# A change to a kernel

A Trainium2 kernel in Tile. Each change is traced through the code before it is run; then its result is given, and at the end why.

## The inputs

From the reference program:

~~~python
D_MODEL = 1024
BATCH = 1
SEQ = 256
DEPTH = 2
PLE_DIM = 256
HEAD_DIM = 128
MIX_WIDTH = D_MODEL
N_HEADS_A = MIX_WIDTH // (2 * HEAD_DIM)
A_QK_DIM = HEAD_DIM // 2
A_V_DIM = HEAD_DIM
N_HEADS_B = MIX_WIDTH // (2 * HEAD_DIM)
N_HEADS_C = MIX_WIDTH // HEAD_DIM
ROPE_THETA = 500000.0
ROPE_FRACTION = 4
QBLK = 128
DILATED_PATTERNS = ((128, 1), (512, 4), (2048, 16))
FORGET_BIAS_INIT = 2.0
RMS_EPS = 1e-6
N_EVEN = (DEPTH + 1) // 2
N_ODD = DEPTH // 2
A_QK_WIDTH = N_HEADS_A * 2 * A_QK_DIM
A_V_WIDTH = N_HEADS_A * A_V_DIM
B_WIDTH = N_HEADS_B * HEAD_DIM
EVEN_IN = 2 * A_QK_WIDTH + A_V_WIDTH + 3 * B_WIDTH + N_HEADS_B + MIX_WIDTH
ODD_IN = 4 * MIX_WIDTH
GRID_W = 64
CTX_LEN = 256
HEAD_DIM_2 = 64
A_HEADS = (D_MODEL // HEAD_DIM_2) // 2
A_KV_HEADS = 2
A_WIDTH = A_HEADS * HEAD_DIM_2
B_HEADS = (D_MODEL // HEAD_DIM_2) // 2
B_WIDTH_2 = B_HEADS * HEAD_DIM_2
DECAY_LORA = 64
ICLR_LORA = 64
GATE_LORA = 128
C_HEADS = D_MODEL // HEAD_DIM_2
C_KV_HEADS = 4
def setup_inputs(seed=0):
    out = dict(first_inputs(seed))
    for name, value in second_inputs(seed + 1).items():
        if name != "x":
            out[name + "_2"] = value
    return out
def setup_inputs(seed=0):
    import zlib
    import numpy as np
    out = dict(_drawn_inputs(seed))
    spreads = {}
    factors = {'norm_g': 4.308,
     'b_forget': 64.0,
     'qn_a': 8.0,
     'kn_a': 8.0,
     'qn_b': 8.0,
     'kn_b': 8.0,
     'lam_q1': 8.0,
     'lam_q2': 2.767,
     'subln_g': 8.0,
     'qn_c': 8.0,
     'kn_c': 8.0,
     'b_mod_2': 11.476,
     'q_gain_2': 64.0,
     'k_gain_2': 64.0,
     'rwkv_w2_2': 5.659,
     'rwkv_a0_2': 3.381,
     'rwkv_a2_2': 2.744,
     'rwkv_k_k_2': 64.0,
     'rwkv_k_a_2': 59.576,
     'rwkv_gn_w_2': 64.0,
     'rwkv_gn_b_2': 64.0,
     'sink_2': 177.449,
     'ctx_2': 5.187,
     'c_ctx_2': 5.608,
     'ffn_in_2': 4.73,
     'ffn_out_2': 4.756,
     'rwkv_r_k_2': 8.0,
     'odd_w_in_2': 8.0,
     'odd_w_out_2': 8.0}
    for name, (base, spread) in spreads.items():
        noise = np.random.default_rng([zlib.crc32(name.encode()), seed]).standard_normal(out[name].shape)
        drawn = base * np.exp(spread * noise) if base else spread * noise
        out[name] = __import__('jax').numpy.asarray(drawn.astype(out[name].dtype))
    for name, factor in factors.items():
        out[name] = (out[name] * factor).astype(out[name].dtype)
    return out
~~~

## The kernel

This version passes the check below. Parts that the changes do not touch are left out, as marked.

~~~python
import functools
import itertools
import math
from contextlib import ExitStack
import numpy as np
import concourse.bass as bass
import concourse.tile as tile
from concourse import mybir
from concourse._compat import with_exitstack
F32 = mybir.dt.float32
F32R = mybir.dt.float32r
AF = mybir.ActivationFunctionType
ALU = mybir.AluOpType
AX = mybir.AxisListType
PSUM = bass.MemoryType.PSUM
NEG = -1.0e30
NS = 4
# ... lines 18 to 25 stand in the diff
WARM = 0
EN = 3
# ... lines 28 to 35 stand in the diff
        0.00027424818836152554, 5.3182982810540125e-05, 1.031338433676865e-05],
    16: [1.0, 0.44036662578582764, 0.193922758102417, 0.08539710938930511, 0.03760603442788124,
         0.016560440883040428, 0.007292666472494602, 0.0032114458736032248, 0.0014142137952148914,
         0.0006227726116776466, 0.00027424818836152554, 0.00012076977145625278, 5.3182982810540125e-05,
         2.3420014258590527e-05, 1.031338433676865e-05, 4.54167093266733e-06],
}
@with_exitstack
def kernel_body(ctx: ExitStack, tc: tile.TileContext, A: dict, out: bass.AP, taps=None):
    nc = tc.nc
    V, S, E = nc.vector, nc.scalar, nc.tensor
    taps = taps or {}
    cpool = ctx.enter_context(tc.tile_pool(name="cpool", bufs=1))
    sm = ctx.enter_context(tc.tile_pool(name="sm", bufs=3))
    uid = [0]
    def nm(s):
        uid[0] += 1
        return f"{s}_{uid[0]}"
    psum, pstack = {}, []
    def open_psum(**conf):
        cm = tc.tile_pool(name=nm("pp"), bufs=1, space=PSUM)
        pool = cm.__enter__()
        pstack.append(cm)
        for tag, n in conf.items():
            psum[tag] = (pool, n)
    def close_psum():
        pstack.pop().__exit__(None, None, None)
    def pst(tag):
        pool, n = psum[tag]
        return pool.tile([128, 512], F32, tag=tag, name=nm(tag), bufs=n)
    MAIN = dict(mm=3, sc=2, tr=1, po=1, wm=1)
    def small(n, tag="s"):
        return sm.tile([128, n], F32, tag=f"{tag}{n}", name=nm("s"))
    def const(name, pool=cpool, tag=None, queue=nc.sync):
        src = A[name]
        t = pool.tile(list(src.shape), F32, tag=tag or name, name=nm(name))
        queue.dma_start(out=t, in_=src)
        return t
    def tap(name, src):
        if name in taps:
            nc.sync.dma_start(out=taps[name], in_=src)
    def r32(ap):
        return ap.bitcast(F32)
    def f32r(ap):
        return ap.bitcast(F32R)
    def split(hi, lo, src):
        S.copy(out=hi, in_=src)
        V.tensor_tensor(out=lo, in0=src, in1=r32(hi), op=ALU.subtract)
# ... lines 83 to 86 left out
    def wload(src, whole=False, raw=None):
# ... lines 88 to 92 left out
        split(hi[:, :n], lo[:, :n], raw[:, :n])
        return (hi, lo, raw) if whole else (hi, lo)
    def mm3(ps, ah, al, bh, bl, first, last):
        E.matmul(out=ps, lhsT=ah, rhs=bh, start=first, stop=False)
        E.matmul(out=ps, lhsT=ah, rhs=bl, start=False, stop=False)
        E.matmul(out=ps, lhsT=al, rhs=bh, start=False, stop=last)
# ... lines 99 to 105 left out
    def stt(o, a, s, b, op0, op1):
        V.scalar_tensor_tensor(out=o, in0=a, scalar=s, in1=b, op0=op0, op1=op1)
    def rsq(o, src, mul, eps, post=None, tag="q"):
# ... lines 109 to 118 left out
        else:
            stt(o, r, post, t, ALU.mult, ALU.mult)
# ... lines 121 to 127 left out
    def open_x():
        nonlocal xres
        xpool[0] = tc.tile_pool(name=nm("xr"), bufs=1, side="right")
# ... lines 131 to 136 left out
    def open_half(i, width=512):
        cm = tc.tile_pool(name=nm("xp"), bufs=1, side="right")
# ... lines 139 to 147 left out
    def close_half(i):
        halves.pop(i).__exit__(None, None, None)
    wpool = [None] * 5
    def open_w():
        wpool[0] = tc.tile_pool(name=nm("wp"), bufs=1, side="right")
# ... lines 153 to 155 left out
    def open_wm(bufs=4):
        wpool[4] = bufs
        wpool[2] = tc.tile_pool(name=nm("wm"), bufs=1, side="right")
# ... lines 159 to 165 left out
    raws = []
    for k in range(0, 8, 2):
        nc.sync.dma_start(out=xres[:, k:k + 2, 0:256], in_=A["xT"][:, k:k + 2])
        if len(raws) < RW:
            raws.append(wraw(A["w_in_even"][4, k // 2]))
# ... lines 171 to 179 left out
        ps = pst(tag)
# ... lines 181 to 197 left out
        ps = pst("sc")
# ... lines 199 to 203 left out
    mods, mpool = {}, [None]
    md = ctx.enter_context(tc.tile_pool(name="md", bufs=1))
    def vectors(l):
        m = cpool.tile([128, 9, 8, 2], F32, tag=f"mod{l}", name=nm("mod"))
        mods[l] = m
        bm = md.tile([128, 72], F32, tag="bm", name=nm("bm"))
        nc.sync.dma_start(out=bm, in_=A["b_mod"][l])
        return m, bm
    def modulation_first():
        m, bm = vectors(0)
        cc = md.tile([128, 8, 2], F32, tag="cc", name=nm("cc"))
        nc.sync.dma_start(out=cc, in_=A["cvec"])
# ... lines 216 to 219 left out
        mods["bm"] = bm
        ps = pst("wm")
        for hf in range(2):
            for c in range(6):
                for g in range(2):
                    raw = wpool[3].tile([128, 4, 256], F32, tag="mraw", name=nm("raw"), bufs=wpool[4])
                    nc.sync.dma_start(out=raw.rearrange("p a b -> p (a b)"), in_=A["w_mod0"][6 * hf + c, g])
# ... lines 227 to 229 left out
                    if hf * c * g < 5:
                        yield
# ... lines 232 to 244 left out
        yield
    def modulation(l, rs):
        if l in mods:
            m, bm = mods[l], mods["bm"]
# ... lines 249 to 252 left out
        raws = []
        def load(n):
            if n < len(work):
                r, q, k = work[n]
                raw = wpool[3].tile([128, 1024], F32, tag="mraw", name=nm("raw"), bufs=wpool[4])
                nc.sync.dma_start(out=raw, in_=A["w_mod"][l, 3 * r + q, k])
                raws.append(raw)
        for n in range(MA):
            load(n)
        for n, (r, q, k) in enumerate(work):
# ... lines 263 to 268 left out
            raw = raws.pop(0)
            for v in range(nv):
# ... lines 271 to 273 left out
                else:
                    stt(acc[:, v], raw, c, acc[:, v], ALU.mult, ALU.add)
            if k == 7:
# ... lines 277 to 281 left out
                if q == 2:
                    yield
                    row = wpool[3].tile([128, 512], F32, tag="row", name=nm("row"), bufs=1)
                    p = slice(0, 64 * nv)
# ... lines 286 to 291 left out
                    for v in range(nv):
                        for hf in range(2):
                            h = slice(4 * hf, 4 * hf + 4)
# ... lines 295 to 298 left out
            yield
    stream = [iter(())]
    fills = [0, 0, 0]
    rate = list(FT)
    def fill(n=1):
        for _ in range(n):
            next(stream[0], None)
    def weave(*gens):
        live = [[iter(g), n] for g, n in gens]
        while live:
            for x in list(live):
                for _ in range(x[1]):
                    if next(x[0], x) is x:
                        live.remove(x)
                        break
    def merge(order, *gens):
        for i in order:
            next(gens[i], None)
            yield
        for g in gens:
            yield from g
    def drain():
        for _ in stream[0]:
            pass
    def rope_tables(pool, half):
# ... lines 324 to 326 left out
        nc.sync.dma_start(out=posi, in_=A["positions"])
# ... lines 328 to 330 left out
        for t in range(2):
# ... lines 332 to 334 left out
            for shift, add in ((0.25, math.pi / 2), (0.0, 0.0)):
# ... lines 336 to 343 left out
                stt(r, n, -c1, ang, ALU.mult, ALU.add)
                stt(r, n, -c2, r, ALU.mult, ALU.add)
                stt(r, n, -c3, r, ALU.mult, ALU.add)
# ... lines 347 to 354 left out
    def gain_tables(pool, gain, cs, half):
        d = gain.shape[-1]
        res = []
        for t in range(2):
            cos, sin = cs[t]
            C = pool.tile([128, d], F32, tag=nm("C"), name=nm("C"))
# ... lines 361 to 364 left out
            stt(Z[:, 0:half], gain[:, half:2 * half], -1.0, sin, ALU.mult, ALU.mult)
# ... lines 366 to 368 left out
    def first_norm(wk, l, hook=None):
        for k in range(8):
            g = ng[:, l, k:k + 1]
            S.activation(out=xh[k][:, 0:256], in_=xres[:, k, 0:256], func=AF.Copy, scale=g)
            stt(xl[k][:, 0:256], xres[:, k, 0:256], g, r32(xh[k][:, 0:256]), ALU.mult, ALU.subtract)
            if hook:
                hook(k)
        return sumsq(wk, slice(0, 256))
    def proj_tok(src, ntok, width=512, kper=2, tok0=0, pre=()):
        pss = [pst("mm" if t < 3 else "sc")[:, :width] for t in range(ntok)]
        for g in range(8 // kper):
# ... lines 380 to 382 left out
            for j in range(kper):
                k = g * kper + j
                for t in range(ntok):
                    sl = slice((tok0 + t) * 128, (tok0 + t + 1) * 128)
                    w = slice(j * width, (j + 1) * width)
                    mm3(pss[t], xh[k][:, sl], xl[k][:, sl], hi[:, w], lo[:, w], k == 0, k == 7)
        return pss
    def projections(w, seq, pre=()):
        for n, c in enumerate(seq):
            pss = proj_tok(w[c], 2, pre=pre)
            pre = [wload(w[seq[n + 1]][g]) for g in range(PRE)] if n + 1 < len(seq) else ()
            yield pss
    def qk_heads(wk, ps, rstd, G, rope, gain, post, dst):
# ... lines 396 to 408 left out
        if rope is not None:
            C, Z = rope
# ... lines 411 to 418 left out
        else:
            for g in range(G):
                stt(yg[:, g], xg[:, g], rs[:, g:g + 1], gain, ALU.mult, ALU.mult)
        transpose4(dst, [y[:, j * 128:(j + 1) * 128] for j in range(4)], lambda o, s: acopy(o, s.rearrange("p (j t) -> p j t", j=4)))
    def out_proj(*a, **k):
        for _ in out_steps(*a, **k):
            pass
    def out_steps(src, kt, mh, ml, evac, ahead=None, k0=0):
        for m in range(8):
# ... lines 428 to 433 left out
            for k in range(kt):
                w = slice(k * 128, (k + 1) * 128)
                mm3(ps[:, :n], hi[:, w], lo[:, w], mh[k], ml[k], k == 0, k == kt - 1)
            evac(m, ps[:, :n])
            yield
    def gate_out(o_sb, zs, hf):
        for q in range(2):
            def cp(_, s, q=q):
                hi, lo = (t[:, :, 256 + q * 128:384 + q * 128] for t in xb[hf])
                split(hi, lo, s.rearrange("p (j t) -> p j t", j=4))
            for hh in (0, 1):
                c = slice(hf * 512 + hh * 256, hf * 512 + hh * 256 + 256)
# ... lines 446 to 461 left out
        ps = pst("tr")
# ... lines 463 to 469 left out
    def even_layer(l):
        with tc.tile_pool(name=nm("ev"), bufs=1) as pk, tc.tile_pool(name=nm("evw"), bufs=2) as wk:
            pre = []
            def hook(k):
                n = k // 2
                if k % 2 and n < len(raws):
                    pre.append(wload(A["w_in_even"][4, n], raw=raws[n]))
# ... lines 477 to 479 left out
            def difference():
# ... lines 481 to 485 left out
                stt(lam[:, 0:1], le[:, 1:2], -1.0, le[:, 0:1], ALU.mult, ALU.add)
                ts(lam[:, 1:2], lam[:, 0:1], -1.0, -lam_init)
            w = A["w_in_even"]
# ... lines 489 to 491 left out
            def qk(c, G, rope, gain, post):
                dst = pk.tile([128, 4, 256], F32, tag=f"qk{c}", name=nm("qk"))
                pss = next(proj)
# ... lines 495 to 497 left out
            def vals(c):
                dst = pk.tile([128, 2, 512], F32, tag=f"v{c}", name=nm("v"))
                pss = next(proj)
# ... lines 501 to 512 left out
            for h in range(4):
                for q in range(2):
                    n = 128 * (q + 1)
                    pz = []
                    for j in range(2):
                        hb = slice(64 * j, 64 * j + 64)
# ... lines 519 to 526 left out
                    stt(pz[0][0][:, :n], pz[0][0][:, :n], r1, pz[1][0][:, :n], ALU.mult, ALU.add)
# ... lines 528 to 532 left out
                    pv(wk, pz[0][0], n, va, slice(h * 128, (h + 1) * 128), oA)
            wfh = pk.tile([128, 32], F32R, tag="wfh", name="wfh")
            wfl = pk.tile([128, 32], F32R, tag="wfl", name="wfl")
            split(wfh, wfl, wf)
            pf = pst("sc")
            for k in range(8):
                f = slice(4 * k, 4 * k + 4)
                mm3(pf[0:4, 0:256], wfh[:, f], wfl[:, f], xh[k][:, 0:256], xl[k][:, 0:256], k == 0, k == 7)
# ... lines 541 to 548 left out
            for t in range(2):
                stt(f[:, t], pft[:, 4 * t:4 * t + 4], rstd[:, t:t + 1], bfor, ALU.mult, ALU.add)
# ... lines 551 to 565 left out
            for hp in range(2):
# ... lines 567 to 570 left out
                for j in range(2):
                    h = 2 * hp + j
                    for q in range(2):
                        stt(biasB[:, q, h], pc[:, j * 256:(j + 1) * 256], cq[:, q, h:h + 1], cmask[:, q], ALU.add, ALU.add)
# ... lines 575 to 578 left out
            for h in range(4):
                for q in range(2):
                    o = o_sb[:, q, h * 128:(h + 1) * 128]
                    i = 2 * h + q
                    stt(o, o, ors[:, i:i + 1], subln, ALU.mult, ALU.mult)
            for h in range(4):
                for q in range(2):
# ... lines 586 to 593 left out
                    pv(wk, p, n, vb, slice(h * 128, (h + 1) * 128), oB)
            for c in range(2):
                pss = next(proj)
# ... lines 597 to 599 left out
            mix_out(A["w_out_even"])
    def odd_layer(l):
        with tc.tile_pool(name=nm("od"), bufs=1) as pk, tc.tile_pool(name=nm("odw"), bufs=2) as wk:
# ... lines 603 to 607 left out
            w = A["w_in_odd"]
# ... lines 609 to 611 left out
            for hf in range(2):
                vt = pk.tile([128, 2, 512], F32, tag=f"v{hf}", name=nm("v"))
                pss = next(proj)
# ... lines 615 to 617 left out
                for c, rope, post in ((hf, tq, 128 ** -0.5), (2 + hf, tk, None)):
                    dst = pk.tile([128, 4, 256], F32, tag=f"qk{c}", name=nm("qk"))
                    pss = next(proj)
# ... lines 621 to 623 left out
                for h in range(4):
                    for q in range(2):
# ... lines 626 to 634 left out
                        pv(wk, p, n, vt, slice(h * 128, (h + 1) * 128), oC)
            for c in range(2):
                pss = next(proj)
# ... lines 638 to 640 left out
            mix_out(A["w_out_odd"])
    def ple(l, en=None):
        with tc.tile_pool(name=nm("pl"), bufs=1) as pk, tc.tile_pool(name=nm("plw"), bufs=2) as wk:
            pT = pk.tile([128, 2, 256], F32, tag="pT", name=nm("pT"))
            nc.sync.dma_start(out=pT, in_=A["pT"][l])
            ph = pk.tile([128, 2, 256], F32R, tag="ph", name=nm("ph"))
            pl_ = pk.tile([128, 2, 256], F32R, tag="pl", name=nm("pl"))
            split(ph, pl_, pT)
            emb = pk.tile([128, 8, 256], F32, tag="emb", name=nm("emb"))
            for g in range(2):
                hi, lo = wload(A["w_ple"][l, g])
                for j in range(4):
                    ps = pst("mm")
                    for k in range(2):
                        w = slice((2 * j + k) * 128, (2 * j + k + 1) * 128)
                        mm3(ps[:, :256], hi[:, w], lo[:, w], ph[:, k], pl_[:, k], k == 0, k == 1)
                    vcopy(emb[:, 4 * g + j], ps[:, :256])
            for k in range(8):
                split(xh[k][:, 0:256], xl[k][:, 0:256], xres[:, k, 0:256])
# ... lines 660 to 663 left out
            def ev(m, ps):
                sg = wk.tile([128, 256], F32, tag="sg", name=nm("sg"))
                S.activation(out=sg, in_=ps, func=AF.Sigmoid)
                tt(sg, sg, emb[:, m], ALU.mult)
                tt(xres[:, m, 0:256], sg, xres[:, m, 0:256], ALU.add)
            out_proj(A["w_ple_gate"][l], 8, [a[:, 0:256] for a in xh], [a[:, 0:256] for a in xl], ev)
# ... lines 670 to 673 left out
    class Entry:
        def __init__(self, l, i, T, tags=("sc", "sc", "sc", "sc"), ahead=True):
            self.cm = tc.tile_pool(name=nm("en"), bufs=1, side="right")
# ... lines 677 to 685 left out
            vcopy(self.bz[:, :, 0:2], mods[l][:, i])
        def tile(self, tag, n, bufs=1):
            return (self.left or self.wk).tile([128, n], F32, tag=tag, name=nm(tag), bufs=bufs)
        def raw(self, k, vs):
            m, i = mods[self.l], self.i
            for v in vs:
                c, s = slice(v * 256, v * 256 + 256), m[:, i + 1, k, v:v + 1]
                S.activation(out=xh[k][:, c], in_=xres[:, k, c], func=AF.Copy, scale=s)
                stt(xl[k][:, c], xres[:, k, c], s, r32(xh[k][:, c]), ALU.mult, ALU.subtract)
            self.square(k, slice(vs[0] * 256, vs[-1] * 256 + 256))
# ... lines 696 to 704 left out
        def last(self, k):
            x = xres[:, k, 0:256]
            self.square(k, slice(0, 256))
# ... lines 708 to 725 left out
        def norm(self, k):
            m, i, T = mods[self.l], self.i, self.T
            x, y = self.tile("nx", 512, 2), self.tile("ny", 512, 2)
            tt(x[:, :T], xres[:, k, :T], (self.ps if k < EN else self.rb)[:, :T], ALU.mult)
            for v in range(T // 256):
                c = slice(v * 256, v * 256 + 256)
                S.activation(out=y[:, c], in_=x[:, c], func=AF.Identity, scale=m[:, i + 1, k, v:v + 1], bias=m[:, i, k, v:v + 1])
            split(xh[k][:, :T], xl[k][:, :T], y[:, :T])
        def norm_half(self, k, v):
            m, i, c = mods[self.l], self.i, slice(v * 256, v * 256 + 256)
            y, b = self.tile("ny", 256, 3), m[:, i, k, v:v + 1]
            stt(y, xres[:, k, c], m[:, i + 1, k, v:v + 1], self.ps[:, 0:256], ALU.mult, ALU.mult)
            S.activation(out=xh[k][:, c], in_=y, func=AF.Identity, bias=b)
            stt(xl[k][:, c], y, b, r32(xh[k][:, c]), ALU.add, ALU.subtract)
        def products(self, ws):
            T = self.T
            pss = [pst("mm")[:, :T] for _ in ws]
            for k in range(8):
                f = slice(k * 128, (k + 1) * 128)
                for ps, (hi, lo, raw) in zip(pss, ws):
                    mm3(ps, hi[:, f], lo[:, f], xh[k][:, :T], xl[k][:, :T], k == 0, k == 7)
                if k == KT:
                    self.total()
                if k == KB:
                    ps = pst(self.tags[1])
                    for n, w in enumerate(ws):
# ... lines 752 to 756 left out
                    acopy(row[:, :128 * len(ws)], ps[:, :128 * len(ws)])
# ... lines 758 to 760 left out
            for n in range(len(ws)):
                E.matmul(out=ps[:, 2 * n:2 * n + 2], lhsT=row[:, n * 128:(n + 1) * 128], rhs=msel[:, 0:2], start=True, stop=True)
            self.add = small(6, "bs")
            vcopy(self.add[:, :2 * len(ws)], ps[:, :2 * len(ws)])
# ... lines 765 to 776 left out
    for k in range(8):
        nc.sync.dma_start(out=xres[:, k, 256:512], in_=A["ctxT"][:, k])
# ... lines 779 to 782 left out
    def resid(l, i, T):
        m = mods[l]
        def ev(k, ps):
            for v in range(T // 256):
                c = slice(v * 256, v * 256 + 256)
                stt(xres[:, k, c], ps[:, c], m[:, i, k, v:v + 1], xres[:, k, c], ALU.mult, ALU.add)
        return ev
    def also(ev, en, n=8):
        def both(k, ps):
# ... lines 792 to 794 left out
            elif not en.ahead:
                en.square(k, slice(0, en.T))
            elif k < n:
                en.raw(k, tuple(range(en.T // 256)))
# ... lines 799 to 801 left out
    def ffn(l, s, T, en, nxt, store=None):
        with tc.tile_pool(name=nm("ff"), bufs=1) as pk, tc.tile_pool(name=nm("ffw"), bufs=2) as wk:
# ... lines 804 to 806 left out
            for part, (f0, nf) in enumerate(FF_PARTS):
                if part == 0:
                    cm = tc.tile_pool(name=nm("ffe"), bufs=1)
                    en.left = cm.__enter__()
                    ws = [wload(A["ffn_in"][l, s, u // 2, u % 2], True) for u in range(2 if T == 512 else 3)]
                    pss = en.products(ws)
                    for k in range(EN):
                        en.norm(k)
                    g, up = en.tile("fg", 512), en.tile("fu", 512)
                    gate1 = wk.tile([128, 512], F32, tag="fg", name=nm("fg")) if len(ws) > 2 else None
                    for ps, x in zip(pss, (g, up, gate1)):
                        tt(x[:, :T], ps, en.rb[:, :T], ALU.mult)
                    for v in range(T // 256):
                        c = slice(v * 256, v * 256 + 256)
                        S.activation(out=g[:, c], in_=g[:, c], func=AF.Silu, bias=en.add[:, v:v + 1])
                        stt(g[:, c], up[:, c], en.add[:, 2 + v:3 + v], g[:, c], ALU.add, ALU.mult)
                        if gate1 is not None:
                            S.activation(out=gate1[:, c], in_=gate1[:, c], func=AF.Silu, bias=en.add[:, 4 + v:5 + v])
                    split(hh[:, 0, :T], hl[:, 0, :T], g[:, :T])
# ... lines 826 to 829 left out
                for j in range(1 - min(part, 1), nf):
                    pss = []
                    first = gate1 if part == 0 and j == 1 else None
                    for u in range(2):
                        if u == 0 and first is not None:
                            continue
                        hi, lo = wload(A["ffn_in"][l, s, f0 + j, u])
                        fill(fills[2])
                        ps = pst("mm")
                        for k in range(8):
                            w = slice(k * 128, (k + 1) * 128)
                            mm3(ps[:, :T], hi[:, w], lo[:, w], xh[k][:, :T], xl[k][:, :T], k == 0, k == 7)
# ... lines 842 to 847 left out
                    split(hh[:, j, :T], hl[:, j, :T], g[:, :T])
                src = A["ffn_out8"][l, s] if part == 0 else A["ffn_out7"][l, s, part - 1]
# ... lines 850 to 877 left out
    def gqa(get, units, store, sink=None, mask=None, tags=("sc", "tr", "po")):
        for q, kv, nk, qS, K, vt in units:
            N = nk * 128
            if True:
# ... lines 882 to 884 left out
                def score(i):
# ... lines 886 to 888 left out
                    c = slice(i, i + 1)
# ... lines 890 to 909 left out
                if sink is None:
                    score(0)
                    for i in range(4):
# ... lines 913 to 915 left out
                        yield
                else:
                    for i in range(4):
                        score(i)
                        yield
# ... lines 921 to 924 left out
                    if q == 1:
                        S.activation(out=se, in_=nmx, func=AF.Exp)
                        stt(den, se, sink[2], den, ALU.mult, ALU.add)
                    V.reciprocal(out=rz, in_=den)
                    for i in range(4):
                        turn(i)
                        yield
# ... lines 932 to 937 left out
                yield
# ... lines 939 to 953 left out
    def even_mixer(l, en):
        T = 512
        close_psum()
        with tc.tile_pool(name=nm("em"), bufs=1) as pk, tc.tile_pool(name=nm("rf"), bufs=2) as fp, \
                tc.tile_pool(name=nm("emd"), bufs=1, space=bass.MemoryType.DRAM) as dp:
# ... lines 959 to 962 left out
            D = dict(q=dram("qd", 4, 8, 128), k=dram("kd", 4, 512), vv=dram("vvd", 4, 128), o=dram("oTd", 8, 512), g=dram("gd", 4, 512), x=en.store, f=dram("fd", 12, 512), lo=dram("lod", 3, 512), v=dram("vd", 4, 512))
            rc = const("rcols", pk)
            C = {n: const(n, pk) for n in ("rwkv_wa", "rtri", "gmask", "tmask", "eye2", "sgn")}
# ... lines 966 to 977 left out
            for n, un in enumerate(order):
                un["dq"], un["dy"], un["u"], un["up"] = dq[n % NS], dy[n % NS], n % 2, n % 4 // 2
# ... lines 980 to 984 left out
            def shift(j, x, f):
                S.activation(out=f, in_=x, func=AF.Copy, scale=c0[:, j:j + 1])
                f2, x2 = f.rearrange("p (s t) -> p s t", s=2), x.rearrange("p (s t) -> p s t", s=2)
                stt(f2[:, :, 1:256], x2[:, :, 0:255], mu[:, 0, j:j + 1], f2[:, :, 1:256], ALU.mult, ALU.add)
                stt(f2[:, :, 0:255], x2[:, :, 1:256], mu[:, 1, j:j + 1], f2[:, :, 0:255], ALU.mult, ALU.add)
# ... lines 990 to 994 left out
            with tc.tile_pool(name=nm("emn"), bufs=1) as wk:
                en.left = wk
                pss = en.products([wload(A["even_r"][12 + j], True) for j in range(2)])
                for k in range(EN):
                    en.norm(k)
                for j in range(2):
                    z, f = en.tile("fu", 512), en.tile("fg", 512, 2)
                    tt(z, pss[j], en.rb, ALU.mult)
                    for v in range(2):
                        c = slice(v * 256, v * 256 + 256)
# ... lines 1005 to 1008 left out
                pre = {14: wload(A["even_r"][14]), 4: wload(A["even_r"][4])} if GA[0][0] == "l" else {}
                prek = [wload(A["even_kv"][g]) for g in range(2)] if GA[0][0] == "k" else ()
                preq = [wload(A["even_q"][0])] if GA[1][0] == "q" else ()
# ... lines 1012 to 1015 left out
            C["up"], C["us"] = [held[0].__enter__(), None], held[1].__enter__()
            with tc.tile_pool(name=nm("ga"), bufs=1) as ga, tc.tile_pool(name=nm("emw"), bufs=2) as wk:
# ... lines 1018 to 1040 left out
                def do_k(_):
                    pss = proj_tok(A["even_kv"], 4, 256, 4, pre=prek)
# ... lines 1043 to 1057 left out
                def do_q(_):
                    pss = proj_tok(A["even_q"], 4, pre=preq)
# ... lines 1060 to 1073 left out
                def shifted(j):
                    hi, lo = pre.pop(j, None) or wload(A["even_r"][j])
                    ps = pst("mm")
                    for k in range(8):
                        w = slice(k * 128, (k + 1) * 128)
                        mm3(ps, hi[:, w], lo[:, w], xh[k], xl[k], k == 0, k == 7)
                    return shift(j, ps, wk.tile([128, 512], F32, tag="rf", name=nm("rf"), bufs=3))
                def do_l(_):
                    low(2, shifted(14))
                def do_r(f):
                    kf = shifted(4 + f)
                    rf = shifted(f)
                    sq = wk.tile([128, 512], F32, tag="qs", name=nm("sq"))
                    S.activation(out=sq, in_=kf, func=AF.Square, scale=rc[:, 0, f:f + 1])
                    rk = wk.tile([128, 512], F32, tag="qy", name=nm("rkr"))
                    stt(rk, rf, rc[:, 2, f:f + 1], kf, ALU.mult, ALU.mult)
                    ps = pst("fr")
                    for i, x in enumerate((sq, rk)):
                        for t in range(4):
                            c = 8 * i + 2 * t
                            E.matmul(out=ps[:, c:c + 2], lhsT=x[:, t * 128:(t + 1) * 128], rhs=hsel, start=True, stop=True)
                    vcopy(bon[:, :, 2 * f:2 * f + 2], ps[:, 8:16].rearrange("p (t a) -> p t a", t=4))
                    rs = small(8, "kkrs")
                    rsq(rs, ps[:, 0:8], 1.0, 1e-6, tag="kk")
                    ps = pst("fr")
                    for t in range(4):
                        rb = wk.tile([128, 2, 64], F32, tag="rb", name=nm("rb"))
                        vcopy(rb, bc(rs[:, 2 * t:2 * t + 2], 64))
                        E.matmul(out=ps[:, t * 128:(t + 1) * 128], lhsT=rb.rearrange("p a b -> p (a b)"), rhs=ident, start=True, stop=True)
                    kk = wk.tile([128, 512], F32, tag="kk", name=nm("kk"), bufs=1)
                    stt(kk, kf, rc[:, 0, f:f + 1], ps, ALU.mult, ALU.mult)
                    for i, x in enumerate((rf, kf, kk)):
                        nc.sync.dma_start(out=D["f"][:, 4 * i + f], in_=x)
                units = [rwkv_in(fp, C, D, un) for un in order]
                def front(u):
                    next(units[u])
                def back(u):
                    order[u].update(next(units[u]))
                def solve(u):
                    rwkv_solve(C, order[u])
                def do_v(f):
                    vf = shifted(8 + f)
                    stage(D["v"][:, :, f * 128:(f + 1) * 128], 4, [vf[:, t * 128:(t + 1) * 128] for t in range(4)])
                do = dict(k=do_k, q=do_q, l=do_l, r=do_r, v=do_v, f=front, b=back, s=solve)
                for what, n in GA:
                    do[what](n)
            close_psum()
            close_w()
            close_half(1)
            close_half(0)
            open_psum(gg=1, m=2, y=1, sc=1, tr=1)
            atto = []
            rwkv(C, D, order, (front, back, solve), bon, yac, attended(l, C, D, fp, atto))
            return mixed(l, D, yac, atto, held)
    def attended(l, C, D, fp, atto):
        up, us = C["up"][0], C["us"]
        def cut(pool, tag, *shape):
# ... lines 1131 to 1152 stand in the diff
            yield
        for m in range(EARLY):
# ... lines 1155 to 1165 stand in the diff
        with tc.tile_pool(name=nm("rk"), bufs=1) as pk:
            eye2 = C["eye2"]
            C["lw"] = []
            for n in range(2):
                C["lw"].append([pk.tile([128, 4, 4, 64], F32, tag=f"lw{n}{ch}", name=nm("lw")) for ch in range(2)])
                for ch in range(2):
                    nc.gpsimd.memset(C["lw"][n][ch], 0.0)
            si = []
            for n in range(2):
                x = pk.tile([128, 2, 2, 4, 64], F32, tag=f"si{n}", name=nm("si"))
                nc.gpsimd.memset(x, 0.0)
                for par in range(2):
                    hb = half(1 - par)
                    for d in range(2):
                        acopy(x[hb, d, par], eye2[hb].unsqueeze(1).to_broadcast([64, 4, 64]))
                si.append(x)
            with tc.tile_pool(name=nm("ru"), bufs=2) as up, tc.tile_pool(name=nm("rw"), bufs=1) as wk, tc.tile_pool(name=nm("at"), bufs=1) as ap:
                stream[0] = merge(ORDER, iter(()), even_attention(D, ap, ("sc", "tr", "tr")))
                C["up"][1], C["wk"] = up, wk
                tm = gate_consts(D, pk)
                side = iter(())
                def steps(p):
                    tiles = ((2, 3), (0, 1))[p // 2]
                    z = {(un["d"], un["t"]): un["z"] for un in order[4 * (p // 2):2 * p + 2]}
                    for n in (0, 1) if p % 2 == 0 else (2, 3):
                        yield from rwkv_step(n, tiles, z, si, yac)
                ahead = 2
                for n in range(8 + ahead):
                    rate[:] = FE.get(n, FT)
                    if n == 8:
                        stream[0] = itertools.chain(stream[0], early)
                    if n < 8:
                        for do, what in zip((back, front, solve), "bfs"):
                            u = n + 2 * (what == "f")
                            if u < 8 and (what, u) not in GA:
                                do(u)
                    if n >= ahead:
                        u = n - ahead
                        for _ in rwkv_maps(C, D, order[u]):
                            fill(rate[3])
                            next(side, None)
                        if u % 2:
                            for _ in steps(u // 2):
                                fill(rate[4])
                            if u == 3:
                                side = itertools.chain(*(g for t in (2, 3) for g in (gates(D, bon, tm, t), readout(D, tm, t, yac[:, t % 2], True))),
                                                       *(gates(D, bon, tm, t) for t in (0, 1)))
                for _ in side:
                    fill(FR)
                drain()
    def mixed(l, D, yac, atto, held):
        close_psum()
        close_psum()
        open_psum(**MAIN)
        open_half(1)
        open_w()
        open_x()
        with tc.tile_pool(name=nm("ro"), bufs=2) as wk:
            def operand(j, c):
                o = wk.tile([128, 512], F32, tag="orel", name=nm("orel"))
                nc.sync.dma_start(out=o[:, c], in_=D["o"][:, j, c])
                split(xh[j][:, c], xl[j][:, c], o[:, c])
            ws = [wraw(A["even_out"][m][:, 0:512]) for m in range(EARLY, 8)]
            side = []
            for t in (0, 1):
                tm = {n: wk.tile([128, 512], F32, tag="ro" + n, name=nm("ro")) for n in ("G", "H", "y2")}
                for i, n in enumerate("GH"):
                    nc.sync.dma_start(out=tm[n], in_=D["g"][:, 2 * t + i])
                side.append(readout(D, tm, t, yac[:, t], False))
            side = itertools.chain(*side)
            for m in range(EARLY, 8):
                nc.sync.dma_start(out=xres[:, m], in_=D["x"][:, m])
            ev = resid(l, 5, 512)
            for m in range(EARLY, 8):
                hi, lo = wload(A["even_out"][m][:, 0:512], raw=ws[m - EARLY])
                ps = pst("mm")
                for k in range(4):
                    w = slice(k * 128, (k + 1) * 128)
                    mm3(ps, hi[:, w], lo[:, w], *atto[k], k == 0, k == 3)
# ... lines 1245 to 1251 stand in the diff
                nc.sync.dma_start(out=xres[:, m], in_=D["x"][:, m])
            for t in (0, 1):
                def cp(_, s, t=t):
                    for j in range(4):
                        k, tk = 4 + j, slice(t * 128, (t + 1) * 128)
                        split(xh[k][:, tk], xl[k][:, tk], s[:, j * 128:(j + 1) * 128])
                transpose4(None, [yac[:, t, j * 128:(j + 1) * 128] for j in range(4)], cp)
        for cm in reversed(held):
            cm.__exit__(None, None, None)
        open_half(0)
        open_wm()
        en = Entry(l, 6, 512)
        out_proj(A["even_out"], 4, xh[4:], xl[4:], also(resid(l, 5, 512), en, 4), k0=4)
        for k in range(4, 8):
            en.raw(k, (0, 1))
        return en
    def gate_consts(D, pool):
        tm = {n: pool.tile([128, w], F32, tag="ro" + n, name=nm("ro")) for n, w in (("gn", 1024), ("g2", 512), ("gl", 256), ("y2", 512), ("G", 512), ("H", 512))}
        nc.sync.dma_start(out=tm["gn"], in_=A["gn"].rearrange("p a x -> p (a x)"))
        nc.sync.dma_start(out=tm["g2"], in_=A["rwkv_g2"])
        return tm
    def gates(D, bon, tm, t):
        G, H = tm["G"], tm["H"]
        tok = slice(t % 2 * 128, t % 2 * 128 + 128)
        nc.sync.dma_start(out=tm["gl"][:, tok], in_=D["lo"][:, 2, t * 128:(t + 1) * 128])
        nc.sync.dma_start(out=H, in_=D["v"][:, t])
        hg = H.rearrange("p (h d) -> p h d", h=8)
        tt(hg, hg, bc(bon[:, t], 64), ALU.mult)
        tt(H, H, tm["gn"][:, 512:], ALU.add)
        yield
        ps = pst("fr")
        E.matmul(out=ps, lhsT=tm["gl"][:, tok], rhs=tm["g2"], start=True, stop=True)
        tt(G, tm["gn"][:, :512], ps, ALU.mult)
        tt(H, H, ps, ALU.mult)
        yield
        if t < 2:
            for i, x in enumerate((G, H)):
                nc.sync.dma_start(out=D["g"][:, 2 * t + i], in_=x)
    def readout(D, tm, t, y, turn):
        y2 = tm["y2"]
        yg, y2g = (a.rearrange("p (h d) -> p h d", h=8) for a in (y, y2))
        s1, s2, mean, rs = (small(8, c) for c in ("gm", "gv", "gu", "gr"))
        V.tensor_reduce(out=s1, in_=yg, axis=AX.X, op=ALU.add)
        ts(mean, s1, 1.0 / 64)
        tt(yg, yg, bc(mean, 64), ALU.subtract)
        S.activation(out=y2, in_=y, func=AF.Square)
        yield
        V.tensor_reduce(out=s2, in_=y2g, axis=AX.X, op=ALU.add)
        rsq(rs, s2, 1.0 / 64, 64e-5, tag="gn")
        yield
# ... lines 1302 to 1304 left out
        yield
        if turn:
            transpose4(y2, [y[:, j * 128:(j + 1) * 128] for j in range(4)], acopy)
            nc.sync.dma_start(out=D["o"][:, 4:8, t * 128:(t + 1) * 128], in_=y2.rearrange("p (j x) -> p j x", j=4))
            yield
    def even_attention(D, pool, tags):
# ... lines 1311 to 1317 left out
        def units():
# ... lines 1319 to 1321 left out
            for kv in range(2):
                for q, nk in enumerate((4, 4, 2, 2)):
                    if q == 0:
                        yield from u
# ... lines 1326 to 1331 left out
                    if len(u) > 1:
                        yield u.pop(0)
            yield from u
# ... lines 1335 to 1337 left out
    def half(i):
        return slice(64 * i, 64 * i + 64)
    def rwkv_in(fp, C, D, un):
        d, t, u, dq = (un[n] for n in ("d", "t", "u", "dq"))
        tok = slice(t * 128, (t + 1) * 128)
        db = half(d)
        rtri, gmask = C["rtri"], C["gmask"]
        def w512(tag, shape=(128, 4, 128), pool=fp, bufs=None):
            return pool.tile(list(shape), F32, tag=tag, name=nm(tag), **({"bufs": bufs} if bufs else {}))
# ... lines 1347 to 1349 left out
        ps, pa = pst("fr"), pst("gh")
# ... lines 1351 to 1353 left out
        sg = w512("sg", (128, 512), bufs=1)
        nc.sync.dma_start(out=sg, in_=A["rwkv_w0"][:, d])
        tt(sg, ps, sg, ALU.add)
        S.activation(out=sg, in_=sg, func=AF.Tanh, scale=0.5)
        S.activation(out=sg, in_=sg, func=AF.Copy, bias=1.0)
        eo = w512("eo", (128, 4, 2, 65))
        ei = w512("ei", (128, 4, 2, 64))
        first = 64 * d
        V.memset(eo[:, :, :, first], 1.0)
        ps = pst("fr")
        for f in range(4):
            E.matmul(out=ps[:, f * 128:(f + 1) * 128], lhsT=sg[:, f * 128:(f + 1) * 128], rhs=rtri[:, d], start=True, stop=True)
        pv4 = ps.rearrange("p (f c t) -> p f c t", f=4, c=2)
        S.activation(out=eo[:, :, :, 1 - d:65 - d], in_=pv4, func=AF.Exp)
        S.activation(out=ei, in_=pv4, func=AF.Exp, scale=-1.0)
# ... lines 1369 to 1376 left out
        yield
        up, wk = C["up"][un["up"]], C["us"]
# ... lines 1379 to 1387 left out
        ar = w512("ar", (128, 4, 3, 128), up)
        for f in range(4):
            for ch in range(2):
                S.activation(out=ar[:, f, 0, ch * 64:ch * 64 + 64], in_=C["eye2"], func=AF.Copy, scale=pc[:, f, ch:ch + 1])
        tt(c4(ar[:, :, 2]), c4(kk), exc, ALU.mult)
        tt(c4(ar[:, :, 1]), c4(rT), inc, ALU.mult)
        tt(by_chunk(ak), by_chunk(ak), ei.rearrange("p f c t -> p (f c) t").unsqueeze(2).to_broadcast([128, 8, 2, 64]), ALU.mult)
# ... lines 1395 to 1397 left out
        g = w512("g", (128, 8, 2, 192), up)
        for ch in range(2):
            cc = slice(ch * 64, ch * 64 + 64)
            pq = pst("gg"), pst("gh")
            for f in range(4):
                for q in range(2):
                    hb = half(q)
                    E.matmul(out=pq[q][:, f * 128:(f + 1) * 128], lhsT=ak[hb, f].rearrange("p a t -> p (a t)")[:, ch * 128:ch * 128 + 128],
                             rhs=ar[hb, f, 1:3, cc], start=True, stop=True)
# ... lines 1407 to 1422 left out
        yield dict(ar=ar, g=g)
# ... lines 1424 to 1440 left out
    def rwkv_maps(C, D, un):
        d, t, u, dy, ar, g = (un[n] for n in ("d", "t", "u", "dy", "ar", "g"))
# ... lines 1443 to 1461 left out
        def product(i):
            T = w512("T1", bufs=1)
# ... lines 1464 to 1473 left out
        yield
        T = product(0)
        yield
        update(T)
        V.transpose(flat(x0), flat(x1))
        yield
        T = product(1)
        am = w512("am", (128, 4, 4, 64), bufs=1)
        ps = pst("m")
        for f in range(4):
            E.transpose(ps[:, f * 128:(f + 1) * 128], ar[:, f, 2], ident)
        acopy(am[:, :, 0:4:3], ps.rearrange("p (f a t) -> p f a t", f=4, a=2))
        ps = pst("m")
        each(ps, lambda ch, h: g[half(1 - ch), h, ch, 128:192], lambda ch, h: lw[ch][half(1 - ch), h // 2, 1 + h % 2])
        acopy(am[:, :, 1:3], ps.rearrange("p (f a t) -> p f a t", f=4, a=2))
        yield
        update(T)
        yield
        for i in range(2):
            ps = pst("m")
            for j in range(4):
                h = 4 * i + j
                for ch in range(2):
                    cb = half(ch)
                    E.matmul(out=ps[cb, j * 128:(j + 1) * 128], lhsT=x1[cb, h], rhs=am[cb, h // 2, 2 * (h % 2):2 * (h % 2) + 2],
                             start=True, stop=True)
            for ch in range(2):
                acopy(lw[ch][half(ch), 2 * i:2 * i + 2], ps[half(ch)].rearrange("p (f a t) -> p f a t", f=2, a=4))
        yield
        z = g.rearrange("p (f a) c t -> p c a f t", a=2)[:, :, :, :, 0:128]
        for ch in range(2):
            for par in range(2):
                ps = pst("m")
                pz = ps.rearrange("p (f t) -> p f t", f=4)
                hb, vb = half(par), half(1 - par)
                for f in range(4):
                    h = 2 * f + par
                    E.matmul(out=ps[:, f * 128:(f + 1) * 128], lhsT=lw[ch].rearrange("p f a t -> p f (a t)")[:, f, par * 128:(par + 1) * 128],
                             rhs=g[:, h, ch, 0:128], start=True, stop=True)
                tt(z[hb, ch, par].rearrange("p f (a t) -> p f a t", a=2), pz[hb].rearrange("p f (a t) -> p f a t", a=2),
                   ar[hb, :, 0:2, ch * 64:ch * 64 + 64], ALU.add)
                acopy(z[vb, ch, par], pz[vb])
        un["z"] = z
        yield
    def rwkv_step(n, tiles, z, si, yac):
        s0, s1 = si[n % 2], si[1 - n % 2]
        where = []
        for d in range(2):
            c = n if d == 0 else 3 - n
            where.append((d, tiles[c // 2], c % 2))
        ps = pst("y")
        for d, t, ch in where:
            for f in range(4):
                for par in range(2):
                    E.matmul(out=ps[half(par), d * 256 + f * 64:d * 256 + f * 64 + 64], lhsT=z[d, t][:, ch, par, f, 0:64],
# ... lines 1529 to 1534 stand in the diff
                for d, t, ch in where:
                    h = 2 * f + par
                    E.matmul(out=ps[half(ch), h * 64:(h + 1) * 64], lhsT=z[d, t][:, ch, par, f, 64:128], rhs=s0[:, d, par, f], start=True, stop=True)
        for d, t, ch in where:
            cb = half(ch)
            if n < 2:
                acopy(yac[cb, t % 2], ps[cb])
            else:
                tt(yac[cb, t % 2], yac[cb, t % 2], ps[cb], ALU.add)
        yield
    def odd_mixer(l, en):
        with tc.tile_pool(name=nm("om"), bufs=1) as pk, tc.tile_pool(name=nm("omw"), bufs=2) as wk:
            ropec = const("ropec", pk)
            wmask = const("wmask", pk)
            sk0 = const("sink", pk)
            sink = pk.tile([128, 2, 16], F32, tag="sink2", name="sink2")
            pads = const("pads", pk)
            ts(sink[:, 0], sk0, -1.0)
            ts(sink[:, 1], sk0, -1.0, 0.0, ALU.mult, ALU.min)
            qS = pk.tile([128, 16, 256], F32R, tag="qS", name="qS1")
            def queries(c):
                pss = proj_tok(A["odd_q"][c], 2)
                for t in range(2):
                    x = wk.tile([128, 512], F32, tag="qs", name=nm("qs"))
                    y = wk.tile([128, 512], F32, tag="qy", name=nm("qy"))
                    S.activation(out=x, in_=pss[t], func=AF.Copy, scale=0.125)
                    rope_pairs(wk, x, 8, ropec[:, t, 0], ropec[:, t, 1], y)
                    halves_of(wk, y, 8, False, qS[:, 8 * c:8 * c + 8, t * 128:(t + 1) * 128])
                    yield
            en.left = wk
            for v in (0, 1):
                en.total(2 * v, 2)
                en.spread(False, 2 * v, 2)
                for k in range(8):
                    en.norm_half(k, v)
            en.close()
            for _ in queries(0):
                pass
            K = pk.tile([128, 4, 2, 384], F32R, tag="K", name="K1")
            vt = pk.tile([128, 3, 256], F32, tag="vt", name="vt1")
            pss = proj_tok(A["odd_kv"], 3, tok0=1)
            for t in range(3):
                x = wk.tile([128, 256], F32, tag="ks", name=nm("ks"))
                y = wk.tile([128, 256], F32, tag="ky", name=nm("ky"))
# ... lines 1579 to 1583 left out
            def store(q, kv, s):
                k = 2 * (kv % 2)
                hi, lo = (t[:, k:k + 2, q * 128:(q + 1) * 128] for t in ob)
                split(hi, lo, s)
# ... lines 1588 to 1595 left out
            def proj(c):
                ev = resid(l, 5, 256)
                return out_steps(A["odd_out"], 4, [oc[c][0][:, k] for k in range(4)], [oc[c][1][:, k] for k in range(4)], also(ev, en) if c else ev, k0=4 * c)
# ... lines 1599 to 1602 left out
            for _ in stream[0]:
                pass
            en = Entry(l, 6, 256)
            for _ in proj(1):
# ... lines 1607 to 1614 left out
    tap("m0", mods[0])
# ... lines 1616 to 1632 left out
    with tc.tile_pool(name="fin", bufs=1) as wk:
# ... lines 1634 to 1703 left out
def _layout(x):
# ... lines 1705 to 1738 left out
    o["even_out"] = _feat_chunks(x["even_w_out_2"][0])
# ... lines 1740 to 1754 left out
def _build(arrays, taps=()):
    import concourse.bacc as bacc
    nc = bacc.Bacc("TRN2", target_bir_lowering=False, num_devices=1)
    A = {n: nc.dram_tensor(f"in_{n}", a.shape, mybir.dt.from_np(a.dtype), kind="ExternalInput").ap() for n, a in arrays.items()}
    out = nc.dram_tensor("out_0", (128, 8, 256), F32, kind="ExternalOutput").ap()
    tp = {n: (nc.dram_tensor(f"tap_{n}", s, F32, kind="ExternalOutput").ap() if s else None) for n, s in dict(taps).items()}
    with tile.TileContext(nc) as tc:
        kernel_body(tc, A, out, tp)
# ... lines 1763 to 1770 left out
~~~

## The check

Each version is built for the chip and then run in the instruction-level simulator with its race detector on. The run must end, and the outputs must be finite and agree with the reference within bounds. A version can fail by a data race, a semaphore race, a deadlock, NaN or inf, wrong values, a read of memory that it has not written, or a refusal by the build. The simulator fills memory that was never written with NaN and refuses most reads of bytes that still belong to an earlier tile. Tile gives a tile its slot at its first write; tiles of one tag take their slots in the order in which the code first writes them, while other ready work may be reordered; a deadlock over slots is found when the kernel is built.

## Change 1, to the kernel above

~~~diff
--- before.py
+++ after.py
@@ -18,8 +18,8 @@
 GA = "l0 q0 r0 r1 r2 r3 k0 f0 v0 b0 s0 f1 f2 b1 f3 s1 v1 v2 v3"
 GA = [(c[0], int(c[1])) for c in GA.split()]
 MA = 2
-FT = (2, 1, 2, 0, 2)
-FE = {8: (2, 2, 2, 1, 2), 9: (2, 2, 2, 0, 2)}
+FT = (2, 1, 2, 0, 1)
+FE = {8: (0, 2, 2, 0, 0), 9: (0, 1, 1, 0, 1)}
 FR = 1
 RW = 2
 PRE = 1
@@ -28,8 +28,8 @@
 KT = 0
 KB = 3
 KS = 2
-ORDER = (0, 1) * 60
-EARLY = 4
+ORDER = (0, 1, 0, 1, 0, 1, 0) * 12
+EARLY = 6
 FF_PARTS = ((0, 8), (8, 7), (15, 7))
 INV_FREQ = {
     8: [1.0, 0.193922758102417, 0.03760603442788124, 0.007292666472494602, 0.0014142137952148914,
@@ -1131,22 +1131,19 @@
             t = pool.tile([128, *shape], F32, tag=tag, name=nm(tag))
             t = t.rearrange({2: "p a b -> p (a b)", 3: "p a b c -> p (a b c)"}[len(shape)])
             return [t[:, i * 512:(i + 1) * 512] for i in range(t.shape[-1] // 512)]
+        raws = [x for _ in range(2) for x in cut(up, "ar", 4, 3, 128)]
         ws = [x for _ in range(2) for x in cut(up, "g", 8, 2, 192)]
-        ws = [ws[2 * m:2 * m + 2] for m in range(EARLY)]
-        xs = [x for _ in range(2) for x in cut(up, "ar", 4, 3, 128)] + cut(fp, "ei", 4, 2, 64) + [fp.tile([128, 512], F32, tag="sg", name=nm("sg"), bufs=1)]
+        ws = [tuple(f32r(x) for x in ws[2 * m:2 * m + 2]) for m in range(EARLY)]
         for m in range(EARLY):
-            ws[m].insert(0, xs.pop(0))
-            nc.sync.dma_start(out=ws[m][0], in_=A["even_out"][m][:, 0:512])
-        for m in range(EARLY):
-            nc.sync.dma_start(out=xs[m], in_=D["x"][:, m])
-        for m in range(EARLY):
-            split(f32r(ws[m][1]), f32r(ws[m][2]), ws[m][0])
-            if m % 2:
-                yield
+            nc.sync.dma_start(out=raws[m], in_=A["even_out"][m][:, 0:512])
         places = [x for _ in range(2) for x in cut(fp, "ak", 4, 4, 64)] + cut(us, "fe", 12, 128) + cut(fp, "ei", 4, 2, 64)
+        def weights(m):
+            split(*ws[m], raws[m])
+            nc.sync.dma_start(out=raws[m], in_=D["x"][:, m])
         for j in range(4):
             o = cut(fp, "eo", 4, 2, 65)[0]
             nc.sync.dma_start(out=o, in_=D["o"][:, j])
+            weights(j)
             hl = [f32r(places.pop(0)) for _ in range(2)]
             split(*hl, o)
             atto.append(hl)
@@ -1155,11 +1152,14 @@
             ps = pst(("gg", "gh")[m % 2])
             for k in range(4):
                 w = slice(k * 128, (k + 1) * 128)
-                mm3(ps, f32r(ws[m][1][:, w]), f32r(ws[m][2][:, w]), *atto[k], k == 0, k == 3)
+                mm3(ps, ws[m][0][:, w], ws[m][1][:, w], *atto[k], k == 0, k == 3)
+            if m + 4 < EARLY:
+                weights(m + 4)
+            x = raws[m]
             for v in range(2):
                 c = slice(v * 256, v * 256 + 256)
-                stt(xs[m][:, c], ps[:, c], mods[l][:, 5, m, v:v + 1], xs[m][:, c], ALU.mult, ALU.add)
-            nc.sync.dma_start(out=D["x"][:, m], in_=xs[m])
+                stt(x[:, c], ps[:, c], mods[l][:, 5, m, v:v + 1], x[:, c], ALU.mult, ALU.add)
+            nc.sync.dma_start(out=D["x"][:, m], in_=x)
             yield
     def rwkv(C, D, order, stages, bon, yac, early):
         front, back, solve = stages
@@ -1245,7 +1245,9 @@
                 for _ in range(2):
                     next(side, None)
                 ev(m, ps)
-                operand(m, slice(256, 512))
+            for j in range(4, 8):
+                next(side, None)
+                operand(j, slice(256, 512))
             for _ in side:
                 pass
             for m in range(EARLY):
@@ -1529,6 +1531,7 @@
                              rhs=s0[:, d, par, f], start=True, stop=True)
         for par, cp in ((0, vcopy), (1, acopy)):
             cp(s1[half(par), :, par].rearrange("p d f v -> p d (f v)"), ps[half(par)].rearrange("p (d x) -> p d x", d=2))
+        yield
         ps = pst("y")
         for f in range(4):
             for par in range(2):
~~~

### Trace

1. The hunks in order.
- H1: `FT` and `FE` change the counts given to `fill`.
- H2: `ORDER` gets a new pattern; `EARLY` goes from 4 to 6.
- H3: `attended` puts the raw weights in `raws` (tag "ar"), hi/lo in `ws` (tag "g"), drops `xs` with its "ei" and "sg" tiles, and adds `weights(m)`, which splits and then reloads `raws[m]` from `D["x"]`.
- H4: the matmul reads `ws[m][0]`, `ws[m][1]`; `weights(m + 4)` follows; the residual is updated in `raws[m]`; PSUM tags "gg", "gh".
- H5: `operand` in `mixed` moves to its own loop over j = 4..7, each after `next(side, None)`; DRAM `D["o"]`.
- H6: a `yield` in `rwkv_step` between two `pst("y")` tiles.

2. H2, `ORDER`. `merge(ORDER, iter(()), even_attention(...))` yields once per entry; entry 0 advances an empty iterator. The pattern only paces the attention stream: 84 entries, 36 of them advancing attention, the rest through `yield from g`. No data changes.

3. H3 sizes. "ar" is 4·3·128 = 1536 columns, 3 pieces of 512; two tiles give 6 `raws`, m = 0..5, matching EARLY = 6. "g" is 8·2·192 = 3072, 6 pieces; two tiles give 12, and `ws[2m:2m+2]` for m = 5 takes 10, 11. Tile counts per tag equal the old ones for "ar" and "g"; "ei" falls from two tiles to one, "sg" to none. `places` is 4 + 3 + 1 = 8, unchanged. No growth in space.

4. Does `weights(m)` overwrite raw weights before they are read? `split` reads `raws[m]` on ScalarE and VectorE; the DMA written after it overwrites the same piece. Program order is load, split, reload, `stt`, store, all on one tile, and Tile tracks these. `weights` runs for j = 0..3 in the first loop, and for 4, 5 at m = 0, 1 (`m + 4 < 6`). Trip m = 4 reads `ws[4]`, written at m = 0; trip m = 5 reads `ws[5]`, written at m = 1. Every `raws[m]` holds x before its `stt`. The f32r views are the same operands the old lines formed at use.

5. Slot order in `attended`. The first "ar" and "g" tiles are first written before the second ones (m ascending). The two "ar" and two "g" tiles need both slots of `C["up"][0]`, held by units with `n % 4 // 2 == 0`: units 0, 1, 4, 5. Unit 5's `z` lives in `g` and is last read in `steps(2)`, at n = 7. The "g" writes come from `weights(0)` onward; if traced earlier they wait for release, as the old splits into the same tiles did. Could the wait form a cycle? The splits sit on ScalarE and VectorE, but Tile may reorder other ready work, and steps(3) uses "y", not tags of `attended`. The pacing is traced in step 6.

6. When does `attended` run? `early` is chained at n = 8, behind whatever attention remains. Fills at n = 8: `rate[3]` = 0, and u = 6 has no steps; `rate[1]`, `rate[2]` act in lines left out. At n = 9: `rate[3]` = 0, `rate[4]` = 1; `steps(3)` has 2 calls × 2 yields = 4 fills. Then `side` and `drain()`. Whether attention's stores to `D["o"][:, 0:4]` precede the loads: the chain exhausts attention first, so they do. The "ak", "eo", "ei", "fe" tiles follow the last `front`/`back` (n ≤ 7). The "gg"/"gh" tiles follow the last `back`. This closes on the chain order.

7. H6. After the new yield `fill` may trace attention ("sc", "tr") or `attended` work; neither uses "y". The first "y" tile is fully read by the `cp` copies before the yield, so its single slot is free for the second. The second group reads `s0`, not written in between. Steps now yield twice per call, with `rate[4]` halved from 2 to 1: the same total.

8. `side` in `rwkv`. It is set at u = 3 and advanced once per yield of `rwkv_maps`. `readout(D, tm, t, yac[:, t % 2], True)` for t = 2, 3 must finish reading `yac` before `steps(2)` (n = 7, u = 5) rewrites it with `acopy`. That pacing depends on the maps' yields and `next(side)`, both unchanged by this diff. These readouts write `D["o"][:, 4:8, t*128:...]` for tokens 256..511, within `rwkv`, so before `mixed`.

9. H5. Old code: `operand(m, ...)` for m = 4..7. With EARLY = 6 the loop covers only m = 6, 7, so the new loop restores j = 4..7: `xh[4..7]`, `xl[4..7]` columns 256:512 are all written, and columns 0:256 by the `cp` of `transpose4`. `operand` reads `o[:, c]` only, the part its DMA wrote. "orel" has 2 slots; each tile is read by its split before the third is written.

10. `mixed` with EARLY = 6. `ws` holds 2 `wraw` tiles where 4 were live before, so fewer slots. `xres[:, 6]`, `xres[:, 7]` load from `D["x"]` and get `ev`; `xres[:, 0..5]` load later from `D["x"]`, updated in `attended` with the same formula `ps * mods[l][:, 5, m, v] + x`. All 8 rows receive the attention half once. The stores in `attended` precede the reloads in program order on a DRAM pool tile. `for _ in side: pass` exhausts the readouts of t = 0, 1 before `yac` is transposed, so the changed `next` counts alter only interleaving. Whether `D["x"]` holds all 8 rows: rows 0..3 were read in `attended` and 4..7 in `mixed` before, written by `en.store` in lines left out, ahead of `rwkv`, since `xres` is reopened only in `mixed`.

11. A subtle case: `cut(up, "g")` tiles traced after unit 5's `g` is last read in program order. The old code had the same tiles with larger fills at n = 8 and 9 (2, 1, 2 against 0, 0, 0). The reads of unit 5's `g`, the last in `steps(2)`, belong to the earlier tile object, and the slot passes only on its release. The first "ar" tile's reload waits on a split that waits on a "g" slot; nothing in `steps(3)` needs that "ar" tile. No cycle is visible in the printed lines.

12. Weighing. No fault follows from the printed lines. The riskiest new access is the reload of `D["x"][:, m]` into `raws[m]`, closed by its place after `split(*ws[m], raws[m])` and before the `stt`, with `if m + 4 < EARLY: weights(m + 4)` covering rows 4 and 5. The remaining risk is a slot deadlock at build from the new pacing. The forecast is a pass.

Verdict before the run: it passes the check (chance of passing: 80 in 100).

### Result

The version passed the check. It also gave the right result on a Trainium2 chip.

## Why change 1 passed

A near version read memory that it had not written, or went out of bounds:

~~~text
RuntimeError: Attempt to read data for sbuf tensor xh_2486_12214 (id: 1842) accessed memory that's potentially conflicting with
  - gp_2308_10975 (line 1313, id: 1758)
  - gp_2426_11663 (line 1313, id: 1821)
~~~

From that version to this one:

~~~diff
--- before.py
+++ after.py
@@ -1246,5 +1246,7 @@
                     next(side, None)
                 ev(m, ps)
-                operand(m, slice(256, 512))
+            for j in range(4, 8):
+                next(side, None)
+                operand(j, slice(256, 512))
             for _ in side:
                 pass
~~~

The weak place is the coupling between `EARLY` and `operand` in `mixed`. The rule comes from the code: `out_proj(A["even_out"], 4, xh[4:], xl[4:], ...)` reads `xh[4..7]` and `xl[4..7]`. The `cp` of `transpose4` writes only tokens 0:256 (t = 0, 1), so `operand` must write columns 256:512 for all four of j = 4..7.

In the old kernel `operand(m, slice(256, 512))` stood inside `for m in range(EARLY, 8)`. `EARLY = 4` protected it, because that loop ran over exactly 4..7. With `EARLY = 6` it runs for 6 and 7 only. The new `for j in range(4, 8)` loop restores all four.

The near version kept the old line, so columns 256:512 of `xh[4]`, `xh[5]`, `xl[4]` and `xl[5]` had no writer. Its message names a read of `xh_2486_12214` over bytes of `gp_2308_10975` and `gp_2426_11663`. These are earlier tiles, likely from `even_attention`, whose pool had closed before `open_half(1)`. The message does not name the reader; it is likely an `mm3` in `out_steps`. On a chip those matmuls would likely take stale bytes and give wrong values (not run). The version with the loop was right on a Trainium2 chip.

The trace in hindsight. Step 9 decided it: with `EARLY = 6` the old loop reaches only m = 6, 7, and the new loop restores j = 4..7.

Steps 6 and 7 count the fills correctly. `FT` and `FE[9]` both halve `rate[4]` from 2 to 1, so each `steps` call keeps 4 fills (2 yields × 2 against 4 × 1). `FE[8]` drops `rate[4]` to 0, but no `steps` call runs at n = 8. Step 11 is false in giving "2, 1, 2 against 0, 0, 0" for both n = 8 and n = 9: those are `rate[0]`, `rate[3]` and `rate[4]` of `FE[8]` only, and `FE[9]` has 2, 0, 2 against 0, 0, 1.

Steps 6 and 10 rested on left-out lines (`rate[1]`, `rate[2]`, `en.store`). The build settles the slot-deadlock doubt of steps 5, 11 and 12.

To carry over. When a constant that bounds a loop changes (here `EARLY`), list every write inside that loop and check whether a later reader needs a fixed range (here `xh[4:]`) that matched the old bound only by coincidence.
